# A change to a kernel

A Trainium2 kernel in raw Bass. Each change is traced through the code before it is run; then its result is given, and at the end why.

## The inputs

From the reference program:

~~~python
D_MODEL = 2048
BATCH = 1
SEQ = 256
DEPTH = 1
HEAD_DIM = 128
MOBA_HEADS = 8
MOBA_WIDTH = MOBA_HEADS * HEAD_DIM
MOBA_BLOCK = 256
MOBA_TOPK = 3
MOBA_Q_CHUNK = 16
DN_HEADS = 8
DN_WIDTH = DN_HEADS * HEAD_DIM
DN_CONV = 4
DN_CHUNK = 64
NORM_EPS = 1e-6
IN_SPLITS = (MOBA_WIDTH, MOBA_WIDTH, MOBA_WIDTH, MOBA_WIDTH,
             3 * DN_WIDTH, DN_WIDTH,
             DN_HEADS, DN_HEADS,
             D_MODEL, D_MODEL)
IN_WIDTH = sum(IN_SPLITS)
kernel_name = "moba_gated_deltanet_hybrid"
_drawn_inputs = setup_inputs
def setup_inputs(seed: int = 0) -> dict:
    key = jax.random.key(seed)
    ks = jax.random.split(key, 12)
    f32 = jnp.float32
    nrm = lambda k, shape, scale: jax.random.normal(k, shape, f32) * scale
    x = jax.random.normal(ks[0], (BATCH, SEQ, D_MODEL), f32)
    norm_gain = 1.0 + nrm(ks[1], (DEPTH, D_MODEL), 0.02)
    w_in = nrm(ks[2], (DEPTH, D_MODEL, IN_WIDTH), D_MODEL ** -0.5)
    conv_w = nrm(ks[3], (DEPTH, DN_CONV, 3 * DN_WIDTH), DN_CONV ** -0.5)
    a_log = jnp.log(jax.random.uniform(ks[4], (DEPTH, DN_HEADS), f32, 1.0, 16.0))
    dt = jnp.exp(jax.random.uniform(ks[5], (DEPTH, DN_HEADS), f32, math.log(1e-3), math.log(1e-1)))
    dt_bias = dt + jnp.log(-jnp.expm1(-dt))
    dn_norm_gain = 1.0 + nrm(ks[6], (DEPTH, HEAD_DIM), 0.02)
    w_branch_a = nrm(ks[7], (DEPTH, MOBA_WIDTH, D_MODEL), MOBA_WIDTH ** -0.5)
    w_branch_b = nrm(ks[8], (DEPTH, DN_WIDTH, D_MODEL), DN_WIDTH ** -0.5)
    w_out = nrm(ks[9], (DEPTH, D_MODEL, D_MODEL), D_MODEL ** -0.5)
    final_norm_gain = 1.0 + nrm(ks[10], (D_MODEL,), 0.02)
    return {"x": x, "norm_gain": norm_gain, "w_in": w_in, "conv_w": conv_w,
            "a_log": a_log, "dt_bias": dt_bias, "dn_norm_gain": dn_norm_gain,
            "w_branch_a": w_branch_a, "w_branch_b": w_branch_b, "w_out": w_out,
            "final_norm_gain": final_norm_gain}
def setup_inputs(seed=0):
    import zlib
    import numpy as np
    out = dict(_drawn_inputs(seed))
    spreads = {}
    factors = {'norm_gain': 4.98, 'dn_norm_gain': 8.0, 'final_norm_gain': 2.866}
    for name, (base, spread) in spreads.items():
        noise = np.random.default_rng([zlib.crc32(name.encode()), seed]).standard_normal(out[name].shape)
        drawn = base * np.exp(spread * noise) if base else spread * noise
        out[name] = __import__('jax').numpy.asarray(drawn.astype(out[name].dtype))
    for name, factor in factors.items():
        out[name] = (out[name] * factor).astype(out[name].dtype)
    return out
~~~

## The kernel

This version passes the check below. Parts that the changes do not touch are left out, as marked.

~~~python
from contextlib import ExitStack
import concourse.bass as bass
from concourse import mybir
ALU = mybir.AluOpType
ACT = mybir.ActivationFunctionType
AX_X = mybir.AxisListType.X
F32 = mybir.dt.float32
F32R = mybir.dt.float32r
P = 128
SEQ, D = 256, 2048
T = SEQ // P
KT = D // P
H = 8
W = H * P
CH = 512
# ... lines 16 to 30 left out
FIRST_O = FIRST_B + NC * BU
LEVELS = 6
# ... lines 33 to 45 stand in the diff
    ctx = ExitStack()
    with ctx:
        def sb(name, shape, dt=F32):
            return ctx.enter_context(nc.sbuf_tensor(name, shape, dt))
        def sem(name):
            return ctx.enter_context(nc.semaphore(name))
# ... lines 52 to 54 left out
        xt_hi = sb("xt_hi", [P, KT, SEQ], F32R)
        xt_lo = sb("xt_lo", [P, KT, SEQ], F32R)
        ya_hi = sb("ya_hi", [P, H, SEQ], F32R)
        ya_lo = sb("ya_lo", [P, H, SEQ], F32R)
        yb_hi = sb("yb_hi", [P, H, SEQ], F32R)
        yb_lo = sb("yb_lo", [P, H, SEQ], F32R)
# ... lines 61 to 66 left out
        alog = sb("alog", [P, H])
        dtb = sb("dtb", [P, H])
# ... lines 69 to 74 stand in the diff
        rx = sb("rx", [P, 6])
        fold = sb("fold", [4 * H, 2 * H])
        half = sb("half", [P, 4])
        tabs = sb("tabs", [P, H, C_ALL])
        hs = sb("hs", [P, C_ALL])
        ba = sb("ba", [P, T, 2 * H])
        sp = sb("sp", [P, 4, T, H])
        gl = sb("gl", [P, T, H])
        cum = sb("cum", [P, 2, T, H])
        dn_nat = sb("dn_nat", [P, T, CH])
        dn_z = sb("dn_z", [P, T, P])
        conv = sb("conv", [P, 3, SEQ])
        convs = sb("convs", [P, 3 * SEQ])
# ... lines 88 to 112 stand in the diff
        mo_nat = sb("mo_nat", [P, T, CH])
        mo_z = sb("mo_z", [P, T, P])
        moT = sb("moT", [P, 2, SEQ])
# ... lines 116 to 122 left out
        pj = [ctx.enter_context(nc.psum_tensor(f"pj{i}", [P, T, CH], F32)) for i in range(2)]
        dn_ps = ctx.enter_context(nc.psum_tensor("dn_ps", [P, 2 * CH], F32))
        mo_ps = ctx.enter_context(nc.psum_tensor("mo_ps", [P, 2 * CH], F32))
        A, B = dn_ps[:, 0:CH], dn_ps[:, CH:2 * CH]
        C, E = mo_ps[:, 0:CH], mo_ps[:, CH:2 * CH]
# ... lines 128 to 133 left out
        const_made, ident_made, const_step = sem("const_made"), sem("ident_made"), sem("const_step")
# ... lines 135 to 139 left out
        ba_done, ba_ready, beta_ready, tab_step, tab_act, g_ready = (sem(n) for n in (
            "ba_done", "ba_ready", "beta_ready", "tab_step", "tab_act", "g_ready"))
        cum_done, cum_ready, tabs_ready, tabs_pool = (sem(n) for n in (
            "cum_done", "cum_ready", "tabs_ready", "tabs_pool"))
# ... lines 144 to 146 left out
        dn_nat_ready, mo_nat_ready, gate_ready = sem("dn_nat_ready"), sem("mo_nat_ready"), sem("gate_ready")
        taps_ready, hs_ready, dec_done = sem("taps_ready"), sem("hs_ready"), sem("dec_done")
# ... lines 149 to 166 stand in the diff
        mo_z_ready, mo_turned, moT_ready, qk_done = (sem(n) for n in (
            "mo_z_ready", "mo_turned", "moT_ready", "qk_done"))
# ... lines 169 to 172 left out
        yaT_done, ya_hi_ready, ya_lo_ready = sem("yaT_done"), sem("ya_hi_ready"), sem("ya_lo_ready")
# ... lines 174 to 180 left out
        block = ctx.enter_context(nc.Block())
# ... lines 182 to 198 left out
        def _(sp):
# ... lines 200 to 253 left out
            for c in range(NC):
                chunk(w_out, c, OU, FIRST_O)
                if c == 0:
# ... lines 257 to 260 left out
                    sp.wait_ge(mT_done, 2 * NC)
                    sp.dma_start(gate[:, NC:NC + NC // 2, :, :].rearrange("p c t n -> p (c t n)"),
                                 final_gain.rearrange("(a n) -> a n", a=1).to_broadcast([P, D])
                                 ).then_inc(gain_landed, 16)
            n = (NC - 1) * CH
            for t, ready, count, cs in ((0, y_dve, 1, (0, n)), (0, y_dve, 2, (n, D)), (1, y_act, 1, (0, CH)),
                                        (1, y_dve, 3, (CH, n)), (1, y_dve, 4, (n, D))):
                sp.wait_ge(ready, count)
                src = last[:, t:t + 1, :] if cs[0] == n else gate[:, cs[0] // CH:cs[1] // CH, t, :]
                sp.dma_start(out[t * P:(t + 1) * P, cs[0]:cs[1]].rearrange("p (c n) -> p c n", n=CH),
                             src).then_inc(stored, 16)
            sp.wait_ge(stored, 16 * 5)
        @block.gpsimd
        def _(pool):
            pool.memset(ident[:, :], 0.0).then_inc(const_step, 1)
            pool.wait_ge(const_step, 1)
# ... lines 277 to 296 stand in the diff
                blocks = m.rearrange("p (b e c) -> p b e c", e=2, c=s)
                pool.memset(m, -1.0 if n == 0 else 1.0).then_inc(const_step, 1)
                done += 1
                pool.wait_ge(const_step, done)
                pool.affine_select(out=blocks, in_=blocks, compare_op=ALU.is_ge, fill=0.0, base=-1,
                                   pattern=[[0, P // (2 * s)], [1, 2], [0, s]], channel_multiplier=0).then_inc(const_step, 1)
                pool.wait_ge(const_step, done + 1)
                pool.affine_select(out=blocks, in_=blocks, compare_op=ALU.is_ge, fill=0.0, base=0,
                                   pattern=[[-2 * s, P // (2 * s)], [0, 2], [0, s]], channel_multiplier=1).then_inc(const_step, 1)
                pool.wait_ge(const_step, done + 2)
                pool.affine_select(out=blocks, in_=blocks, compare_op=ALU.is_ge, fill=0.0, base=s - 1,
                                   pattern=[[2 * s, P // (2 * s)], [0, 2], [0, s]], channel_multiplier=-1).then_inc(const_step, 1)
                done += 3
            for h in range(H):
                pool.memset(tabs[:, h, C_SLOPE:C_SLOPE + 1], 2.0 ** (-8.0 * (h + 1) / H) / SCALE).then_inc(tabs_pool, 1)
            pool.wait_ge(const_step, done)
            pool.memset(ysb[:, :, :, :], 0.0).then_inc(const_made, 1)
            def inv_sqrt(dst, src, n):
                return pool.tensor_tensor(dst, src, half[:, 0:n], ALU.pow)
            def output_norm(h):
                pool.wait_ge(o_mean, h + 1)
                inv_sqrt(ro[:, 1, :], ro[:, 0, :], T).then_inc(ro_ready, 1)
            def head(h, first):
                if not first:
                    output_norm(h - 1)
# ... lines 322 to 350 stand in the diff
            pool.wait_ge(tabs_pool, H)
            pool.wait_ge(tabs_ready, 3)
# ... lines 353 to 359 left out
            for c in range(NC - 1):
                for t in range(T):
                    pool.wait_ge(f_squared, T * c + t + 1)
                    g = gate[:, c, t, :]
                    pool.tensor_tensor(g, g, fg[:, c * CH:(c + 1) * CH], ALU.mult).then_inc(f_gained, 1)
            for t in range(T):
                pool.wait_ge(f_mean, t + 1)
                inv_sqrt(fr[:, 2, t:t + 1], fr[:, 1, t:t + 1], 1).then_inc(fr_ready, 1)
        @block.tensor
        def _(pe):
# ... lines 370 to 406 left out
            def first_unit():
# ... lines 408 to 412 left out
                for k in range(UK):
# ... lines 414 to 418 left out
                    for t in range(T):
# ... lines 420 to 423 left out
                        mm = pe.matmul(pj[0][:, t, :], xt_lo[:, k, tok], w_hi[:, 0, cs], start=False, stop=False)
# ... lines 425 to 427 left out
            def dn_step(s, h, first=False):
                if s == S_TURN:
# ... lines 430 to 432 left out
                    for p in range(3):
                        for t in range(T):
                            mm = pe.transpose(dn_ps[:, (p * T + t) * P:(p * T + t + 1) * P],
                                              dn_nat[:, t, p * P:(p + 1) * P], ident[:, :])
                    mm.then_inc(dn_turned, 1)
                if s == S_DEC:
                    pe.wait_ge(hs_ready, h + 1)
                    if not first:
                        pe.wait_ge(ya_ready, T * h)
                    for t in range(T):
# ... lines 443 to 469 stand in the diff
                        pe.wait_ge(x1_step, 2 * h + 2)
                    else:
                        pe.wait_ge(xsT_ready, LEVELS * h + n)
                    for t in range(T):
                        mm = pe.transpose(B[:, t * P:(t + 1) * P], xs[:, T + t, :], ident[:, :])
# ... lines 475 to 483 stand in the diff
                    for t in range(T):
                        mm = pe.matmul(packed(A, 0, n)[:, t], mt[:, n, t, :], x[:, t], start=True, stop=True)
                    mm.then_inc(y_done, 1)
                if s in S_XY:
                    n = S_XY.index(s)
                    pe.wait_ge(y_ready, LEVELS * h + n + 1)
                    xT = halves(xs[:, T:2 * T, :], n, 1)
# ... lines 491 to 514 stand in the diff
                        mm = pe.transpose(A[:, t * P:(t + 1) * P], yb[:, t, :], ident[:, :])
                    mm.then_inc(ybT_done, 1)
# ... lines 517 to 525 stand in the diff
                                              mo_nat[:, t, p * P:(p + 1) * P], ident[:, :])
# ... lines 527 to 532 stand in the diff
                    pe.wait_ge(prob_ready, T * h + T)
                    for i in range(3):
                        mm = pe.transpose(C[:, i * P:(i + 1) * P], prob[:, i * P:(i + 1) * P], ident[:, :])
                    mm.then_inc(pt_done, 1)
                if s == M_PV:
                    pe.wait_ge(pt_ready, h + 1)
                    v = [mo_nat[:, t, 2 * P:3 * P] for t in range(T)]
                    pe.matmul(E[:, 0:P], probT[:, 0:P], v[0], start=True, stop=True)
                    pe.matmul(E[:, P:2 * P], probT[:, P:2 * P], v[0], start=True, stop=False)
                    pe.matmul(E[:, P:2 * P], probT[:, 2 * P:3 * P], v[1], start=False, stop=True).then_inc(pv_done, 1)
                if s == M_YT:
                    pe.wait_ge(ya_ready, T * h + T)
                    for t in range(T):
                        mm = pe.transpose(C[:, t * P:(t + 1) * P], ya[:, t, :], ident[:, :])
                    mm.then_inc(yaT_done, 1)
            def beta_decay_inputs():
# ... lines 549 to 552 left out
                for k in range(KT):
                    pe.matmul(E[0:2 * n, 0:SEQ], wba_parts[:, k, :, :].rearrange("p e n -> p (e n)"), xt_hi[:, k, :],
                              start=(k == 0), stop=False)
                    mm = pe.matmul(E[0:n, 0:SEQ], wba_parts[:, k, 0, :], xt_lo[:, k, :], start=False, stop=(k == KT - 1))
# ... lines 557 to 671 left out
        def _(act):
# ... lines 673 to 694 left out
            def start_stats():
                act.wait_ge(wba_landed, 16)
                act.activation(wba_parts[:, :, 0, :], wba[:, :].rearrange("p (k n) -> p k n", k=KT),
                               ACT.Copy).then_inc(wba_hi_ready, 1)
                act.activation(gate[:, NC:NC + NC // 2, :, :].rearrange("p c t n -> p (c t n)"), x_sb[:, 0, :], ACT.Square,
                               accum_out=rx[:, 0:1]).then_inc(x_squared_act, 1)
            def tables():
                act.wait_ge(ba_done, 1)
                act.activation(baT[:, :], E[0:4 * H, 0:SEQ], ACT.Copy).then_inc(baT_ready, 1)
                act.wait_ge(rx_ready, 1)
                act.wait_ge(ba_turned, 1)
                for t in range(T):
                    act.activation(ba[:, t, :], C[:, t * 2 * H:(t + 1) * 2 * H], ACT.Copy,
                                   scale=rx[:, 4 + t:5 + t]).then_inc(ba_ready, 1)
                act.wait_ge(ba_ready, T)
                act.activation(ba[:, :, 0:H], ba[:, :, 0:H], ACT.Exp, scale=-1.0).then_inc(beta_exp, 1)
                act.wait_ge(tab_step, 2)
                act.activation(sp[:, 1, :, :], sp[:, 1, :, :], ACT.Exp).then_inc(tab_act, 1)
                act.wait_ge(small_landed, 48)
# ... lines 714 to 722 stand in the diff
                        act.wait_ge(rx_ready, 1)
                    if not first:
                        act.wait_ge(dn_turned, h)
                        act.wait_ge(dn_z_ready, h)
                    for t in range(T):
                        wait_chunk(act, t, 3 * h, UNITS * h + UNITS // 3 - 1)
# ... lines 729 to 737 stand in the diff
                    act.activation(convs[:, :], conv[:, :, :].rearrange("p a t -> p (a t)"), ACT.Silu).then_inc(convs_ready, 1)
# ... lines 739 to 764 stand in the diff
                if s in S_Y:
# ... lines 766 to 777 stand in the diff
                    for t in range(T):
                        act.activation(mt[:, 2, t, :], B[:, (1 + t) * P:(2 + t) * P], ACT.Square,
                                       accum_out=so[:, t:t + 1]).then_inc(o_squared, 1)
                if s == S_YT:
                    act.wait_ge(ybT_done, h + 1)
                    act.activation(yb_hi[:, bass.ds(h, 1), :].rearrange("p a n -> p (a n)"), A[:, 0:SEQ],
                                   ACT.Copy).then_inc(yb_hi_ready, 1)
            def mo_step(s, h, first=False):
                if s == M_TURN - 2:
# ... lines 787 to 789 left out
                    for t in range(T):
                        wait_chunk(act, t, 3 * h + 1, UNITS * h + 2 * UNITS // 3 - 1)
                        act.activation(mo_nat[:, t, :], pj[1][:, t, :], ACT.Copy,
                                       scale=rx[:, 4 + t:5 + t]).then_inc(mo_nat_ready, 1)
# ... lines 794 to 799 left out
                if s == M_EXP:
# ... lines 801 to 803 left out
                    act.activation(prob[:, 0:P], sm[:, 0:P], ACT.Exp, bias=mx[:, 0:1], scale=SCALE,
                                   accum_out=mx[:, 2:3]).then_inc(prob_ready, 1)
                    act.activation(prob[:, P:3 * P], sm[:, P:3 * P], ACT.Exp, bias=mx[:, 1:2], scale=SCALE,
                                   accum_out=mx[:, 3:4]).then_inc(prob_ready, 1)
# ... lines 808 to 810 left out
                if s == M_YT:
                    act.wait_ge(yaT_done, h + 1)
                    act.activation(ya_hi[:, bass.ds(h, 1), :].rearrange("p a n -> p (a n)"), C[:, 0:SEQ],
                                   ACT.Copy).then_inc(ya_hi_ready, 1)
            def gates(h, t):
                wait_chunk(act, t, 3 * h + 2, UNITS * h + UNITS - 1)
                act.activation(gate[:, bass.ds(h, 1), t, :].rearrange("p a n -> p (a n)"), pj[0][:, t, :],
                               ACT.Copy, scale=rx[:, 4 + t:5 + t]).then_inc(gate_ready, 1)
            def iteration(h, first):
                for s in range(SLOTS):
                    if first and s == 2 * XU - 6:
                        start_stats()
                    if first and s == 2 * XU - 1:
                        tables()
                    if not first:
                        dn_step(s + SLOTS, h - 1)
                    dn_step(s, h, first)
# ... lines 828 to 835 stand in the diff
                    if s % 2 == (1 if s >= SLOTS - 2 else 0) and not (first and n < XU):
                        split(n % RING, h * UNITS + n, (h * (UNITS // RING) + n // RING + 1) * 32)
# ... lines 838 to 840 left out
            def tail_split(n):
                if n < FIRST_O + NC * OU - RING:
                    split(n % RING, n, (n // RING + 1) * 32)
                else:
                    slot = n % RING
                    act.wait_ge(w_landed[slot], (n // RING + 1) * 32 - (16 if slot == 0 else 0))
                    act.activation(parts(n)[0], w_raw[:, slot, :], ACT.Copy).then_inc(hi_ready, 1)
# ... lines 848 to 885 left out
        def _(dve):
# ... lines 887 to 924 left out
            def tables():
# ... lines 926 to 930 left out
                dve.scalar_tensor_tensor(out=sp[:, 1, :, :], in0=sp[:, 0, :, :], scalar=-1.0, in1=sp[:, 0, :, :],
                                         op0=ALU.mult, op1=ALU.min).then_inc(tab_step, 1)
                dve.wait_ge(beta_exp, 1)
                dve.tensor_scalar(ba[:, :, 0:H], ba[:, :, 0:H], 1.0, None, ALU.add).then_inc(beta_ready, 1)
                dve.wait_ge(beta_ready, 1)
                dve.reciprocal(tabs[:, :, C_BETA:C_BETA + T].rearrange("p h t -> p t h"), ba[:, :, 0:H]).then_inc(beta_ready, 1)
                dve.wait_ge(tab_act, 3)
                dve.scalar_tensor_tensor(out=sp[:, 3, :, :], in0=sp[:, 0, :, :], scalar=0.0, in1=sp[:, 2, :, :],
                                         op0=ALU.max, op1=ALU.add).then_inc(tab_step, 1)
                dve.wait_ge(tab_step, 3)
                dve.scalar_tensor_tensor(out=gl[:, :, :], in0=sp[:, 3, :, :], scalar=-1.0,
                                         in1=alog[:, None, :].to_broadcast([P, T, H]), op0=ALU.mult,
                                         op1=ALU.mult).then_inc(g_ready, 1)
            def tables_cumulated():
                dve.wait_ge(cum_done, 1)
                c0 = C[:, 64:64 + T * H].rearrange("p (t h) -> p t h", t=T)
                dve.tensor_copy(cum[:, 0, :, :], c0).then_inc(cum_ready, 1)
                dve.wait_ge(cum_ready, 1)
# ... lines 949 to 962 stand in the diff
                        dve.wait_ge(dn_turned, h + 1)
                        dve.wait_ge(taps_ready, h + 1)
                        if not first:
                            dve.wait_ge(convs_ready, h)
                    for back in ((0, 1) if s == S_TURN else (2, 3)):
# ... lines 968 to 977 stand in the diff
                            if back == 0:
                                dve.tensor_scalar(conv[:, p, :], u_, tap, None, ALU.mult).then_inc(conv_step, 1)
                            else:
                                dve.wait_ge(conv_step, 12 * h + 3 * (back - 1) + p + 1)
# ... lines 982 to 1048 stand in the diff
                    for t in range(T):
                        dve.scalar_tensor_tensor(out=yb[:, t, :], in0=B[:, (1 + t) * P:(2 + t) * P], scalar=r[:, t:t + 1],
                                                 in1=dn_z[:, t, :], op0=ALU.mult, op1=ALU.mult).then_inc(yb_ready, 1)
                if s == S_YT:
                    dve.wait_ge(yb_hi_ready, h + 1)
                    hd = bass.ds(h, 1)
                    dve.tensor_tensor(yb_lo[:, hd, :], A[:, 0:SEQ].rearrange("p (a n) -> p a n", a=1),
                                      yb_hi[:, hd, :].bitcast(F32), ALU.subtract).then_inc(yb_lo_ready, 1)
            def mo_step(s, h, first=False):
                if s == M_QK:
# ... lines 1059 to 1062 left out
                    dve.scalar_tensor_tensor(out=sm[:, :], in0=far[:, :], scalar=hs[:, C_SLOPE:C_SLOPE + 1],
                                             in1=E[:, 0:3 * P], op0=ALU.mult, op1=ALU.add).then_inc(sm_ready, 1)
# ... lines 1065 to 1196 left out
~~~

## The check

Each version is built for the chip and then run in the instruction-level simulator with its race detector on. The run must end, and the outputs must be finite and agree with the reference within bounds. A version can fail by a data race, a semaphore race, a deadlock, NaN or inf, wrong values, a read of memory that it has not written, or a refusal by the build. The simulator fills memory that was never written with NaN and refuses most reads of bytes that still belong to an earlier tile.

## Change 1, to the kernel above

~~~diff
--- before.py
+++ after.py
@@ -33,13 +33,14 @@
 EPS = 1e-6
 SCALE = float(P) ** -0.5
 FAR = -1e30
-C_CONV, C_G, C_CUM, C_BETA, C_BEG, C_EG, C_DL, C_SLOPE, C_ALL = 0, 12, 14, 16, 18, 19, 20, 21, 22
+C_CONV, C_G, C_CUM, C_BETA, C_REST, C_SLOPE, C_ALL = 0, 12, 14, 16, 18, 19, 20
 XU = KT // UK
-S_TURN, S_DEC, S_NAT, S_BACK, S_KK = 18, 20, 24, 29, 31
-S_Y = [35, 39, 43, 47, 51, 54]
+S_TURN, S_DEC, S_KK = 18, 20, 24
+S_Y = [31, 35, 39, 43, 47, 51]
 S_XY = [y + 1 for y in S_Y]
 S_XT = [y - 1 for y in S_Y]
-S_U, S_S1, S_WS, S_O1, S_YT = 56, 58, 59, 60, 64
+S_Y0, S_R1, S_Y1, S_O, S_YT = 53, 55, 57, 59, 63
+Q00, Q01, K00, K01, Q11, K11 = range(6)
 M_TURN, M_QK, M_EXP, M_PT, M_PV, M_YT = 34, 37, 40, 42, 44, 47
 def build(nc, x, norm_gain, w_in, conv_w, a_log, dt_bias, dn_norm_gain, w_a, w_b, w_out,
           final_gain, out):
@@ -69,6 +70,7 @@
         ident = sb("ident", [P, P])
         ones = sb("ones", [P, P])
         causal = sb("causal", [P, P])
+        later = sb("later", [P, P])
         neg1 = sb("neg1", [P, P])
         levels = sb("levels", [P, LEVELS, P])
         far = sb("far", [P, 3 * P])
@@ -88,25 +90,18 @@
         baT = convs[0:4 * H, 2 * SEQ:3 * SEQ]
         rows = convs[:, 0:P]
         wba = conv[:, 0, :]
-        ss = sb("ss", [P, 4])
-        rn = sb("rn", [P, 2, 4])
-        dsub = sb("dsub", [P, T, P])
-        decay = sb("decay", [P, T, P])
-        tin = sb("tin", [P, T, 3, P])
-        qg1 = sb("qg1", [P, P])
-        kbg1 = sb("kbg1", [P, P])
-        kd0 = sb("kd0", [P, P])
+        ssk = sb("ssk", [P, T])
+        ssq = sb("ssq", [P, T])
+        kn = sb("kn", [P, 4, T])
+        qn = sb("qn", [P, T])
+        decay = sb("decay", [P, 3, P])
         vb = sb("vb", [P, T, P])
-        tT = sb("tT", [P, 7 * P])
-        lt = sb("lt", [P, T, P])
-        intra = sb("intra", [P, T, P])
+        kk = sb("kk", [P, 6, P])
         mt = sb("mt", [P, LEVELS, T, P])
         xs = sb("xs", [P, 2 * T, P])
         ysb = sb("ysb", [P, LEVELS, T, P])
-        u = sb("u", [P, T, P])
-        wT = sb("wT", [P, P])
-        s1 = sb("s1", [P, P])
-        vnew = sb("vnew", [P, P])
+        y = sb("y", [P, T, P])
+        r1 = sb("r1", [P, P])
         so = sb("so", [P, 2])
         ro = sb("ro", [P, 2, 2])
         yb = sb("yb", [P, T, P])
@@ -149,18 +144,15 @@
         dn_turned, conv_step, convs_ready, nat_done = (sem(n) for n in (
             "dn_turned", "conv_step", "convs_ready", "nat_done"))
         dn_z_ready, dn_zg_ready = sem("dn_z_ready"), sem("dn_zg_ready")
-        dsub_ready, dexp_ready, decay_ready = sem("dsub_ready"), sem("dexp_ready"), sem("decay_ready")
-        norm_squared, norm_eps, norm_ready = (sem(n) for n in (
-            "norm_squared", "norm_eps", "norm_ready"))
-        scaled_dve, scaled_act, scaled_pool = sem("scaled_dve"), sem("scaled_act"), sem("scaled_pool")
-        back_done, tT_act, tT_dve, kk_done = sem("back_done"), sem("tT_act"), sem("tT_dve"), sem("kk_done")
-        lt_ready, intra_ready, mt_ready = sem("lt_ready"), sem("intra_ready"), sem("mt_ready")
+        dsub_ready, dexp_ready = sem("dsub_ready"), sem("dexp_ready")
+        q_squared, k_squared, norm_eps, norm_inv, weight_ready, norm_ready, qn_ready = (sem(n) for n in (
+            "q_squared", "k_squared", "norm_eps", "norm_inv", "weight_ready", "norm_ready", "qn_ready"))
+        vb_ready, kk_done, kk_ready, mt_ready = sem("vb_ready"), sem("kk_done"), sem("kk_ready"), sem("mt_ready")
         x1_step, xT_turned = sem("x1_step"), sem("xT_turned")
         y_done, y_ready, xy_done, xs_ready, xsT_ready = (sem(n) for n in (
             "y_done", "y_ready", "xy_done", "xs_ready", "xsT_ready"))
-        u_done, u_ready, wT_ready, s1_done, s1_ready = (sem(n) for n in (
-            "u_done", "u_ready", "wT_ready", "s1_done", "s1_ready"))
-        ws_done, vnew_ready, o_done = sem("ws_done"), sem("vnew_ready"), sem("o_done")
+        y0_done, y0_ready, cross_done, r1_ready, y1_done, y1_ready, o_done = (sem(n) for n in (
+            "y0_done", "y0_ready", "cross_done", "r1_ready", "y1_done", "y1_ready", "o_done"))
         o_squared, o_mean, ro_ready, yb_ready = (sem(n) for n in (
             "o_squared", "o_mean", "ro_ready", "yb_ready"))
         ybT_done, yb_hi_ready, yb_lo_ready = sem("ybT_done"), sem("yb_hi_ready"), sem("yb_lo_ready")
@@ -277,20 +269,24 @@
             pool.affine_select(out=ident[:, :], in_=ident[:, :], compare_op=ALU.not_equal, fill=1.0, base=0,
                                pattern=[[-1, P]], channel_multiplier=1).then_inc(ident_made, 1)
             pool.memset(ones[:, :], 1.0).then_inc(const_step, 1)
-            pool.memset(half[:, :], -0.5).then_inc(const_step, 1)
-            pool.wait_ge(const_step, 3)
+            pool.memset(half[:, 0:2], -0.5).then_inc(const_step, 1)
+            pool.memset(half[:, 2:4], 0.5).then_inc(const_step, 1)
+            pool.memset(later[:, :], 0.0).then_inc(const_step, 1)
+            pool.wait_ge(const_step, 5)
+            pool.affine_select(out=later[:, :], in_=later[:, :], compare_op=ALU.is_ge, fill=FAR, base=0,
+                               pattern=[[1, P]], channel_multiplier=-1).then_inc(const_step, 1)
             pool.affine_select(out=causal[:, :], in_=ones[:, :], compare_op=ALU.is_ge, fill=0.0, base=0,
                                pattern=[[1, P]], channel_multiplier=-1).then_inc(const_step, 1)
             pool.iota(sm[:, 0:P], pattern=[[1, P]], base=0, channel_multiplier=-1,
                       allow_small_or_imprecise_dtypes=True).then_inc(const_step, 1)
             pool.iota(sm[:, P:3 * P], pattern=[[1, 2 * P]], base=-P, channel_multiplier=-1,
                       allow_small_or_imprecise_dtypes=True).then_inc(const_step, 1)
-            pool.wait_ge(const_step, 6)
+            pool.wait_ge(const_step, 9)
             pool.affine_select(out=far[:, 0:P], in_=sm[:, 0:P], compare_op=ALU.is_ge, fill=FAR, base=0,
                                pattern=[[-1, P]], channel_multiplier=1).then_inc(const_step, 1)
             pool.affine_select(out=far[:, P:3 * P], in_=sm[:, P:3 * P], compare_op=ALU.is_ge, fill=FAR, base=P,
                                pattern=[[-1, 2 * P]], channel_multiplier=1).then_inc(const_step, 1)
-            done = 8
+            done = 11
             for n in range(LEVELS + 1):
                 s = 1 << n
                 m = neg1[:, :] if n == 0 else levels[:, n - 1, :]
@@ -322,29 +318,23 @@
                 if not first:
                     pool.wait_ge(conv_step, 12 * h)
                     pool.wait_ge(sm_ready, h)
-                    pool.wait_ge(scaled_act, 3 * h)
-                    pool.wait_ge(scaled_dve, 3 * h)
+                    pool.wait_ge(dsub_ready, 3 * h)
+                    pool.wait_ge(weight_ready, h)
                 row = tabs[:, bass.ds(h, 1), :]
                 pool.tensor_copy(hs[:, 0:C_G], row[:, :, 0:C_G].rearrange("p a c -> p (a c)")).then_inc(taps_ready, 1)
                 if first:
-                    pool.wait_ge(tabs_ready, 8)
+                    pool.wait_ge(tabs_ready, 6)
                 pool.tensor_copy(hs[:, C_G:C_ALL], row[:, :, C_G:C_ALL].rearrange("p a c -> p (a c)")).then_inc(hs_ready, 1)
                 pool.wait_ge(dn_z_ready, h + 1)
                 pool.tensor_tensor(dn_z[:, :, :], dn_z[:, :, :],
                                    dn_gain[:, None, :].to_broadcast([P, T, P]), ALU.mult).then_inc(dn_zg_ready, 1)
                 pool.wait_ge(norm_eps, h + 1)
                 if not first:
-                    pool.wait_ge(scaled_dve, 3 * h)
-                inv_sqrt(rn[:, 1, :], rn[:, 0, :], 4).then_inc(norm_ready, 1)
-                pool.wait_ge(scaled_dve, 3 * h + 1)
-                if not first:
-                    pool.wait_ge(s1_done, h)
-                for dst, t, col in ((kd0, 0, C_DL), (kbg1, 1, C_BEG)):
-                    pool.tensor_tensor(dst[:, :], tin[:, t, 0, :], hs[:, col:col + 1].to_broadcast([P, P]),
-                                       ALU.mult).then_inc(scaled_pool, 1)
-                pool.wait_ge(lt_ready, h + 1)
+                    pool.wait_ge(vb_ready, T * h)
+                pool.tensor_tensor(kn[:, 3, :], kn[:, 0, :], half[:, 2:4], ALU.pow).then_inc(norm_ready, 1)
+                pool.wait_ge(kk_ready, T * (h + 1))
                 for n in range(LEVELS):
-                    pool.tensor_tensor(mt[:, n, :, :], lt[:, :, :],
+                    pool.tensor_tensor(mt[:, n, :, :], kk[:, K00:K11 + 1:K11 - K00, :],
                                        levels[:, n, None, :].to_broadcast([P, T, P]), ALU.mult).then_inc(mt_ready, 1)
             pool.wait_ge(rx_mean, 1)
             inv_sqrt(rx[:, 4:6], rx[:, 2:4], T).then_inc(rx_ready, 1)
@@ -443,27 +433,19 @@
                         mm = pe.matmul(E[:, t * P:(t + 1) * P], hs[:, C_G + t:C_G + t + 1].to_broadcast([P, P]),
                                        causal[:, :], start=True, stop=True)
                     mm.then_inc(dec_done, 1)
-                if s == S_NAT:
+                if s == S_KK:
                     pe.wait_ge(convs_ready, h + 1)
-                    for i in range(3 * T):
-                        mm = pe.transpose(dn_ps[:, i * P:(i + 1) * P], convs[:, i * P:(i + 1) * P], ident[:, :])
+                    qkv = convs[:, :].rearrange("p (a t n) -> p a t n", a=3, t=T)
+                    pe.matmul(A, qkv[:, 1, 0, :], convs[:, 0:2 * SEQ], start=True, stop=True)
+                    pe.matmul(B[:, 0:2 * P], qkv[:, 1, 1, :], qkv[:, 0:2, 1, :], start=True, stop=True).then_inc(kk_done, 1)
+                    if not first:
+                        pe.wait_ge(ya_lo_ready, h)
+                    for t in range(T):
+                        pe.transpose(C[:, t * P:(t + 1) * P], qkv[:, 2, t, :], ident[:, :])
+                    pe.wait_ge(dsub_ready, 3 * (h + 1))
+                    for t in range(T):
+                        mm = pe.transpose(E[:, t * P:(t + 1) * P], qkv[:, 0, t, :], ident[:, :])
                     mm.then_inc(nat_done, 1)
-                if s == S_BACK:
-                    pe.wait_ge(scaled_dve, 3 * h + 3)
-                    pe.wait_ge(scaled_act, 3 * h + 3)
-                    for t in range(T):
-                        for p in range(3):
-                            i = 3 * t + p
-                            pe.transpose(dn_ps[:, i * P:(i + 1) * P], tin[:, t, p, :], ident[:, :])
-                    pe.transpose(dn_ps[:, 6 * P:7 * P], qg1[:, :], ident[:, :]).then_inc(back_done, 1)
-                if s == S_KK:
-                    pe.wait_ge(tT_act, h + 1)
-                    pe.wait_ge(tT_dve, h + 1)
-                    for t in range(T):
-                        o = 3 * P * t
-                        mm = pe.matmul(A[:, 2 * P * t:2 * P * (t + 1)], tT[:, o:o + P], tT[:, o + P:o + 3 * P],
-                                       start=True, stop=True)
-                    mm.then_inc(kk_done, 1)
                 if s in S_XT:
                     n = S_XT.index(s)
                     if n == 0:
@@ -475,9 +457,6 @@
                     mm.then_inc(xT_turned, 1)
                 if s in S_Y:
                     n = S_Y.index(s)
-                    if n == 0:
-                        pe.wait_ge(lt_ready, h + 1)
-                        pe.wait_ge(intra_ready, h + 1)
                     pe.wait_ge(xs_ready, LEVELS * h + n + 1)
                     pe.wait_ge(mt_ready, LEVELS * h + n + 1)
                     x = halves(xs[:, 0:T, :], n, 0)
@@ -491,24 +470,20 @@
                     for t in range(T):
                         mm = pe.matmul(packed(B, T, n)[:, t], ysb[:, n, t, :], xT[:, t], start=True, stop=True)
                     mm.then_inc(xy_done, 1)
-                if s == S_U:
+                if s == S_Y0:
                     pe.wait_ge(xsT_ready, LEVELS * h + LEVELS)
-                    pe.wait_ge(scaled_pool, 2 * h + 2)
-                    for t in range(T):
-                        pe.matmul(A[:, t * P:(t + 1) * P], xs[:, T + t, :], vb[:, t, :], start=True, stop=True)
-                    pe.matmul(B[:, 3 * P:4 * P], kbg1[:, :], xs[:, T + 1, :], start=True, stop=True).then_inc(u_done, 1)
-                if s == S_S1:
-                    pe.wait_ge(u_ready, h + 1)
-                    pe.wait_ge(wT_ready, h + 1)
-                    pe.matmul(B[:, P:2 * P], intra[:, 0, :], u[:, 0, :], start=True, stop=True)
-                    pe.matmul(B[:, 0:P], kd0[:, :], u[:, 0, :], start=True, stop=True).then_inc(s1_done, 1)
-                if s == S_WS:
-                    pe.wait_ge(s1_ready, h + 1)
-                    pe.matmul(A[:, 3 * P:4 * P], wT[:, :], s1[:, :], start=True, stop=True).then_inc(ws_done, 1)
-                if s == S_O1:
-                    pe.wait_ge(vnew_ready, h + 1)
-                    pe.matmul(B[:, 2 * P:3 * P], tT[:, 6 * P:7 * P], s1[:, :], start=True, stop=False)
-                    pe.matmul(B[:, 2 * P:3 * P], intra[:, 1, :], vnew[:, :], start=False, stop=True).then_inc(o_done, 1)
+                    pe.matmul(A[:, 0:P], xs[:, T, :], vb[:, 0, :], start=True, stop=True).then_inc(y0_done, 1)
+                if s == S_R1:
+                    pe.wait_ge(y0_ready, h + 1)
+                    pe.matmul(B[:, P:2 * P], kk[:, Q00, :], y[:, 0, :], start=True, stop=True)
+                    pe.matmul(B[:, 0:P], kk[:, K01, :], y[:, 0, :], start=True, stop=True).then_inc(cross_done, 1)
+                if s == S_Y1:
+                    pe.wait_ge(r1_ready, h + 1)
+                    pe.matmul(A[:, P:2 * P], xs[:, T + 1, :], r1[:, :], start=True, stop=True).then_inc(y1_done, 1)
+                if s == S_O:
+                    pe.wait_ge(y1_ready, h + 1)
+                    pe.matmul(B[:, 2 * P:3 * P], kk[:, Q01, :], y[:, 0, :], start=True, stop=False)
+                    pe.matmul(B[:, 2 * P:3 * P], kk[:, Q11, :], y[:, 1, :], start=False, stop=True).then_inc(o_done, 1)
                 if s == S_YT:
                     pe.wait_ge(yb_ready, T * h + T)
                     for t in range(T):
@@ -517,9 +492,7 @@
             def mo_step(s, h, first=False):
                 if s == M_TURN:
                     pe.wait_ge(mo_nat_ready, T * h + T)
-                    pe.wait_ge(dsub_ready, T * h + T)
-                    if not first:
-                        pe.wait_ge(ya_lo_ready, h)
+                    pe.wait_ge(vb_ready, T * h + T)
                     for p in range(2):
                         for t in range(T):
                             mm = pe.transpose(C[:, (p * T + t) * P:(p * T + t + 1) * P],
@@ -527,6 +500,7 @@
                     mm.then_inc(mo_turned, 1)
                 if s == M_QK:
                     pe.wait_ge(moT_ready, h + 1)
+                    pe.wait_ge(q_squared, T * h + T)
                     pe.matmul(E[:, 0:P], moT[:, 0, 0:P], moT[:, 1, 0:P], start=True, stop=True)
                     pe.matmul(E[:, P:3 * P], moT[:, 0, P:2 * P], moT[:, 1, :], start=True, stop=True).then_inc(qk_done, 1)
                 if s == M_PT:
@@ -714,9 +688,6 @@
                 act.activation(alog[:, :], alog[:, :], ACT.Exp).then_inc(tab_act, 1)
                 act.wait_ge(tab_act, 2)
                 act.activation(sp[:, 2, :, :], sp[:, 1, :, :], ACT.Ln, bias=ones[:, 0:1]).then_inc(tab_act, 1)
-            def tables_cumulated():
-                act.wait_ge(cum_ready, 2)
-                act.activation(sp[:, 0:2, :, :], cum[:, :, :, :], ACT.Exp).then_inc(tab_act, 1)
             def dn_step(s, h, first=False):
                 if s == S_TURN - 2:
                     if first:
@@ -729,9 +700,9 @@
                         act.activation(dn_nat[:, t, :], pj[0][:, t, :], ACT.Copy,
                                        scale=rx[:, 4 + t:5 + t]).then_inc(dn_nat_ready, 1)
                 if s == S_DEC + 1:
-                    act.wait_ge(dsub_ready, T * h + T)
-                    act.activation(dsub[:, :, :], dsub[:, :, :], ACT.Exp).then_inc(dexp_ready, 1)
-                if s == S_NAT - 1:
+                    act.wait_ge(dsub_ready, 3 * (h + 1))
+                    act.activation(decay[:, :, :], decay[:, :, :], ACT.Exp).then_inc(dexp_ready, 1)
+                if s == S_KK - 1:
                     act.wait_ge(conv_step, 12 * h + 12)
                     if not first:
                         act.wait_ge(nat_done, h)
@@ -739,26 +710,20 @@
                     if not first:
                         act.wait_ge(yb_ready, T * h)
                     act.activation(dn_z[:, :, :], dn_nat[:, :, 3 * P:4 * P], ACT.Silu).then_inc(dn_z_ready, 1)
-                if s == S_NAT:
+                if s == S_KK:
                     act.wait_ge(nat_done, h + 1)
                     if not first:
-                        act.wait_ge(norm_eps, h)
-                    for i in range(2 * T):
-                        act.activation(mt[:, i // 2, i % 2, :], dn_ps[:, i * P:(i + 1) * P], ACT.Square,
-                                       accum_out=ss[:, i:i + 1]).then_inc(norm_squared, 1)
-                if s == S_NAT + 2:
-                    if not first:
-                        act.wait_ge(back_done, h)
-                    act.wait_ge(scaled_dve, 3 * h + 1)
-                    for t in range(T):
-                        act.activation(tin[:, t, 1, :], tin[:, t, 0, :], ACT.Copy,
-                                       scale=hs[:, C_BETA + t:C_BETA + t + 1]).then_inc(scaled_act, 1)
-                    act.wait_ge(scaled_dve, 3 * h + 2)
-                    act.activation(qg1[:, :], tin[:, 1, 2, :], ACT.Copy,
-                                   scale=hs[:, C_EG:C_EG + 1]).then_inc(scaled_act, 1)
-                if s == S_BACK:
-                    act.wait_ge(back_done, h + 1)
-                    act.activation(tT[:, 0:4 * P], dn_ps[:, 0:4 * P], ACT.Copy).then_inc(tT_act, 1)
+                        act.wait_ge(qn_ready, h)
+                    for t in range(T):
+                        act.activation(mt[:, 0, t, :], E[:, t * P:(t + 1) * P], ACT.Square,
+                                       accum_out=ssq[:, t:t + 1]).then_inc(q_squared, 1)
+                if s == S_KK + 2:
+                    act.wait_ge(norm_ready, h + 1)
+                    if not first:
+                        act.wait_ge(r1_ready, h)
+                    for t in range(T):
+                        act.activation(vb[:, t, :], C[:, t * P:(t + 1) * P], ACT.Copy,
+                                       scale=kn[:, 3, t:t + 1]).then_inc(vb_ready, 1)
                 if s in S_XT:
                     act.wait_ge(xT_turned, LEVELS * h + S_XT.index(s) + 1)
                     act.activation(xs[:, 0:T, :].rearrange("p t n -> p (t n)"), B[:, 0:T * P], ACT.Copy).then_inc(xs_ready, 1)
@@ -766,12 +731,15 @@
                     n = S_Y.index(s)
                     act.wait_ge(y_done, LEVELS * h + n + 1)
                     act.activation(halves(ysb[:, n, :, :], n, 0), packed(A, 0, n), ACT.Copy).then_inc(y_ready, 1)
-                if s == S_U:
-                    act.wait_ge(u_done, h + 1)
+                if s == S_Y0:
+                    act.wait_ge(y0_done, h + 1)
                     if not first:
                         act.wait_ge(o_done, h)
-                    act.activation(u[:, :, :].rearrange("p t n -> p (t n)"), A[:, 0:T * P], ACT.Copy).then_inc(u_ready, 1)
-                if s == S_O1:
+                    act.activation(y[:, 0, :], A[:, 0:P], ACT.Copy).then_inc(y0_ready, 1)
+                if s == S_Y1:
+                    act.wait_ge(y1_done, h + 1)
+                    act.activation(y[:, 1, :], A[:, P:2 * P], ACT.Copy).then_inc(y1_ready, 1)
+                if s == S_O:
                     act.wait_ge(o_done, h + 1)
                     if not first:
                         act.wait_ge(o_mean, h)
@@ -828,8 +796,6 @@
                     mo_step(s, h, first)
                     if s == SLOTS - 2:
                         gates(h, 0)
-                    if first and s == 2 * XU:
-                        tables_cumulated()
                     if s == SLOTS - 1:
                         gates(h, 1)
                     n = s // 2 + LEAD
@@ -949,14 +915,12 @@
                 dve.tensor_tensor(cum[:, 1, :, :], C[:, 128:128 + T * H].rearrange("p (t h) -> p t h", t=T),
                                   cum[:, 0, :, :], ALU.subtract).then_inc(cum_ready, 1)
                 dve.wait_ge(g_ready, 1)
+                dve.wait_ge(cum_ready, 2)
                 dve.tensor_copy(tabs[:, :, C_G:C_G + T].rearrange("p h t -> p t h"), gl[:, :, :]).then_inc(tabs_ready, 1)
                 dve.tensor_copy(tabs[:, :, C_CUM:C_CUM + T].rearrange("p h t -> p t h"),
                                 cum[:, 0, :, :]).then_inc(tabs_ready, 1)
-                dve.wait_ge(tab_act, 4)
                 dve.wait_ge(beta_ready, 2)
-                dve.tensor_copy(tabs[:, :, C_EG], sp[:, 0, 1, :]).then_inc(tabs_ready, 1)
-                dve.tensor_copy(tabs[:, :, C_DL], sp[:, 1, 0, :]).then_inc(tabs_ready, 1)
-                dve.tensor_tensor(tabs[:, :, C_BEG], sp[:, 0, 1, :], tabs[:, :, C_BETA + 1], ALU.mult).then_inc(tabs_ready, 1)
+                dve.tensor_copy(tabs[:, :, C_REST], cum[:, 1, 0, :]).then_inc(tabs_ready, 1)
             def dn_step(s, h, first=False):
                 if s in (S_TURN, S_DEC):
                     if s == S_TURN:
@@ -968,10 +932,13 @@
                         if back == 2:
                             dve.wait_ge(dec_done, h + 1)
                             if not first:
-                                dve.wait_ge(decay_ready, h)
-                            for t in range(T):
-                                dve.tensor_scalar(dsub[:, t, :], E[:, t * P:(t + 1) * P], hs[:, C_CUM + t:C_CUM + t + 1],
-                                                  0.0, ALU.subtract, ALU.min).then_inc(dsub_ready, 1)
+                                dve.wait_ge(kk_ready, T * h)
+                            for block, t in ((0, 0), (2, 1)):
+                                dve.scalar_tensor_tensor(out=decay[:, block, :], in0=E[:, t * P:(t + 1) * P],
+                                                         scalar=hs[:, C_CUM + t:C_CUM + t + 1], in1=later[:, :],
+                                                         op0=ALU.subtract, op1=ALU.add).then_inc(dsub_ready, 1)
+                            dve.tensor_scalar(decay[:, 1, :], E[:, P:2 * P], hs[:, C_REST:C_REST + 1],
+                                              0.0, ALU.add, ALU.min).then_inc(dsub_ready, 1)
                         for p in range(3):
                             tap = hs[:, C_CONV + 4 * p + 3 - back:C_CONV + 4 * p + 4 - back]
                             u_ = dn_ps[:, p * SEQ:(p + 1) * SEQ]
@@ -982,67 +949,65 @@
                                 dve.scalar_tensor_tensor(out=conv[:, p, back:SEQ], in0=u_[:, 0:SEQ - back], scalar=tap,
                                                          in1=conv[:, p, back:SEQ], op0=ALU.mult,
                                                          op1=ALU.add).then_inc(conv_step, 1)
-                if s == S_NAT:
-                    dve.wait_ge(norm_squared, 2 * T * (h + 1))
-                    if not first:
-                        dve.wait_ge(norm_ready, h)
-                    dve.tensor_scalar(rn[:, 0, :], ss[:, :], EPS, None, ALU.add).then_inc(norm_eps, 1)
-                    r = rn[:, 1, :]
-                    dve.wait_ge(norm_ready, h + 1)
-                    ps = dn_ps[:, 0:6 * P].rearrange("p (a t n) -> p a t n", a=3, t=T)
-                    if not first:
-                        dve.wait_ge(back_done, h)
-                        dve.wait_ge(scaled_pool, 2 * h)
-                        dve.wait_ge(u_done, h)
-                    dve.tensor_tensor(tin[:, :, 0, :], ps[:, 1], r[:, 2:4, None].to_broadcast([P, T, P]),
-                                      ALU.mult).then_inc(scaled_dve, 1)
-                    dve.scalar_tensor_tensor(out=tin[:, :, 2, :], in0=ps[:, 0], scalar=SCALE,
-                                             in1=r[:, 0:2, None].to_broadcast([P, T, P]), op0=ALU.mult,
-                                             op1=ALU.mult).then_inc(scaled_dve, 1)
-                    dve.tensor_tensor(vb[:, :, :], ps[:, 2], hs[:, C_BETA:C_BETA + 2, None].to_broadcast([P, T, P]),
-                                      ALU.mult).then_inc(scaled_dve, 1)
-                if s == S_BACK:
-                    dve.wait_ge(back_done, h + 1)
-                    if not first:
-                        dve.wait_ge(o_done, h)
-                    dve.tensor_copy(tT[:, 4 * P:7 * P], dn_ps[:, 4 * P:7 * P]).then_inc(tT_dve, 1)
-                    dve.wait_ge(dexp_ready, h + 1)
-                    dve.tensor_tensor(decay[:, :, :], dsub[:, :, :], causal[:, None, :].to_broadcast([P, T, P]),
-                                      ALU.mult).then_inc(decay_ready, 1)
                 if s == S_KK:
                     dve.wait_ge(kk_done, h + 1)
-                    dve.wait_ge(decay_ready, h + 1)
-                    if not first:
+                    if not first:
+                        dve.wait_ge(weight_ready, h)
+                        dve.wait_ge(norm_ready, h)
+                        dve.wait_ge(vb_ready, T * h)
+                    for t, own in ((0, A[:, K00 * P:(K00 + 1) * P]), (1, B[:, P:2 * P])):
+                        dve.tensor_tensor_reduce(xs[:, t, :], own, ident[:, :], 1.0, 0.0, ALU.mult, ALU.add,
+                                                 ssk[:, t:t + 1]).then_inc(k_squared, 1)
+                    dve.wait_ge(k_squared, T * (h + 1))
+                    dve.tensor_scalar(kn[:, 0, :], ssk[:, :], EPS, None, ALU.add).then_inc(norm_eps, 1)
+                    dve.wait_ge(norm_eps, h + 1)
+                    dve.reciprocal(kn[:, 1, :], kn[:, 0, :]).then_inc(norm_inv, 1)
+                    dve.wait_ge(norm_inv, h + 1)
+                    dve.tensor_tensor(kn[:, 2, :], kn[:, 1, :], hs[:, C_BETA:C_BETA + T], ALU.mult).then_inc(weight_ready, 1)
+                    dve.wait_ge(weight_ready, h + 1)
+                    dve.wait_ge(dexp_ready, h + 1)
+                    if not first:
+                        dve.wait_ge(o_done, h)
                         dve.wait_ge(mt_ready, LEVELS * h)
-                        dve.wait_ge(u_done, h)
-                    ps = A.rearrange("p (t a n) -> p t a n", t=T, a=2)
-                    dve.tensor_tensor(lt[:, :, :], ps[:, :, 0, :], decay[:, :, :], ALU.mult).then_inc(lt_ready, 1)
-                    dve.wait_ge(lt_ready, h + 1)
-                    dve.tensor_tensor(u[:, :, :], lt[:, :, :], neg1[:, None, :].to_broadcast([P, T, P]),
-                                      ALU.mult).then_inc(x1_step, 1)
+                    dve.scalar_tensor_tensor(
+                        out=kk[:, Q00:K01 + 1, :].rearrange("p (a b) n -> p a (b n)", a=2),
+                        in0=A.rearrange("p (a n) -> p a n", a=2), scalar=kn[:, 2, 0:1],
+                        in1=decay[:, None, 0:2, :].rearrange("p e b n -> p e (b n)").to_broadcast([P, 2, 2 * P]),
+                        op0=ALU.mult, op1=ALU.mult).then_inc(kk_ready, 1)
+                    dve.scalar_tensor_tensor(
+                        out=kk[:, Q11:K11 + 1, :], in0=B[:, 0:2 * P].rearrange("p (a n) -> p a n", a=2),
+                        scalar=kn[:, 2, 1:2], in1=decay[:, 2:3, :].to_broadcast([P, 2, P]),
+                        op0=ALU.mult, op1=ALU.mult).then_inc(kk_ready, 1)
+                if s == S_KK + 2:
+                    dve.wait_ge(kk_ready, T * (h + 1))
+                    dve.tensor_tensor(xs[:, 0:T, :], kk[:, K00:K11 + 1:K11 - K00, :],
+                                      neg1[:, None, :].to_broadcast([P, T, P]), ALU.mult).then_inc(x1_step, 1)
                     dve.wait_ge(x1_step, 2 * h + 1)
-                    dve.tensor_tensor(xs[:, T:2 * T, :], u[:, :, :], ident[:, None, :].to_broadcast([P, T, P]),
+                    if not first:
+                        dve.wait_ge(y1_done, h)
+                    dve.tensor_tensor(xs[:, T:2 * T, :], xs[:, 0:T, :], ident[:, None, :].to_broadcast([P, T, P]),
                                       ALU.add).then_inc(x1_step, 1)
-                    dve.tensor_tensor(intra[:, :, :], ps[:, :, 1, :], decay[:, :, :], ALU.mult).then_inc(intra_ready, 1)
+                    dve.wait_ge(q_squared, T * (h + 1))
+                    if not first:
+                        dve.wait_ge(o_mean, h)
+                    dve.tensor_scalar(qn[:, :], ssq[:, :], EPS, EPS * P, ALU.add, ALU.mult).then_inc(qn_ready, 1)
                 if s in S_XY:
                     n = S_XY.index(s)
                     dve.wait_ge(xy_done, LEVELS * h + n + 1)
                     xT = halves(xs[:, T:2 * T, :], n, 1)
                     dve.tensor_tensor(xT, xT, packed(B, T, n), ALU.subtract).then_inc(xsT_ready, 1)
-                if s == S_U:
-                    dve.wait_ge(u_done, h + 1)
-                    dve.tensor_copy(wT[:, :], B[:, 3 * P:4 * P]).then_inc(wT_ready, 1)
-                if s == S_S1:
-                    dve.wait_ge(s1_done, h + 1)
-                    dve.tensor_copy(s1[:, :], B[:, 0:P]).then_inc(s1_ready, 1)
-                if s == S_WS:
-                    dve.wait_ge(ws_done, h + 1)
-                    dve.tensor_tensor(vnew[:, :], u[:, 1, :], A[:, 3 * P:4 * P], ALU.subtract).then_inc(vnew_ready, 1)
-                if s == S_O1 + 1:
+                if s == S_R1:
+                    dve.wait_ge(cross_done, h + 1)
+                    if not first:
+                        dve.wait_ge(y1_done, h)
+                    dve.tensor_tensor(r1[:, :], vb[:, 1, :], B[:, 0:P], ALU.subtract).then_inc(r1_ready, 1)
+                if s == S_O + 1:
                     dve.wait_ge(o_squared, T * (h + 1))
+                    dve.wait_ge(qn_ready, h + 1)
                     if not first:
                         dve.wait_ge(ro_ready, h)
-                    dve.tensor_scalar(ro[:, 0, :], so[:, :], 1.0 / P, EPS, ALU.mult, ALU.add).then_inc(o_mean, 1)
+                    dve.scalar_tensor_tensor(out=ro[:, 0, :], in0=so[:, :], scalar=1.0 / P, in1=qn[:, :],
+                                             op0=ALU.mult, op1=ALU.add).then_inc(o_mean, 1)
                     dve.wait_ge(dn_zg_ready, h + 1)
                     dve.wait_ge(ro_ready, h + 1)
                     r = ro[:, 1, :]
~~~

### Trace

1. Hunks in order.
- Constants: `C_REST` replaces three table columns and `C_ALL` is 20. The slots are renumbered, and `Q00..K11` are indices 0 to 5.
- SBUF: `later`, `ssk`, `ssq`, `kn`, `qn`, `decay[P,3,P]`, `kk[P,6,P]`, `y` and `r1` replace `ss`, `rn`, `dsub`, `tin`, `tT`, `lt`, `intra`, `u`, `wT` and others. The net size shrinks.
- Semaphores: new `q_squared`, `k_squared`, `weight_ready`, `kk_ready`, `vb_ready`, `y0_*`, `y1_*` and so on.
- Pool constants: `half` in two parts, `later`, and new `const_step` counts.
- Pool `head`: reuse waits, square root of the key norm, and `mt` built from `kk`.
- Tensor: products into A and B, v transposes into C, q transposes into E, then the solve steps.
- Scalar: squares of E into `mt[:, 0]`, `vb` from C, `y`.
- Vector: tables, `decay`, `kk`, `xs`, `qn`, `r1`, `ro`.

2. Constants. The memsets of `ident`, `ones`, two `half` parts and `later` make 5, matching `wait_ge(const_step, 5)`. The selects for `later` and `causal` and two iotas make 9, and two `far` selects make 11, matching `done = 11`. `half[:, 0:2]` is -0.5 and every remaining `inv_sqrt` has n at most 2. `half[:, 2:4]` serves the new `pow` with 0.5. Counts agree.

3. Tables. Three earlier increments plus G, CUM and REST make 6, the new Pool wait. `C_REST` gets `cum[:, 1, 0, :]`, shape [P,H], after `cum_ready` 2. Columns 0-11 taps, 12-13 G, 14-15 CUM, 16-17 beta, 18 REST and 19 slope fill `hs` to 20. The removed exponentials have no reader left in the diff.

4. Is the algebra sound? With y_j = |k_j| v_j − Σ (k_j·k_l) w_l y_l and w = beta/(|k|²+eps), the system matches the delta rule. `kn[:, 3, :]` is |k| and `kn[:, 2, :]` is w. The q norm and scale cancel in the output norm, leaving eps·P·(ssq+eps), which is `qn`. `later` adds -1e30 below the causal line, so Exp gives zero. The block indices agree: A holds Q00, Q01, K00, K01 and B holds Q11, K11, and `kk[:, 2:6:3]` picks 2 and 5. `decay` 0, 1, 2 are own, cross, own. Values close.

5. Is E or C overwritten while read? The q transposes wait `dsub_ready, 3 * (h + 1)`, so the Vector engine has read E. The v transposes wait `ya_lo_ready, h`. Afterwards M_QK waits `q_squared` and M_TURN waits `vb_ready`, so Scalar reads of E and C precede the next writes. For the first head, C's table readers precede `hs_ready`, which the tensor engine waited for at S_DEC. Banks close.

6. Are A and B safe? The products wait `convs_ready`, which follows the twelve `conv_step` increments reading `dn_ps`. The first transpose into B waits `x1_step, 2h+2`, after `kk_ready`. The tail alternates: `y0_done`, `y0_ready`, `cross_done`, `r1_ready`, `y1_done`, `y1_ready`, `o_done`. Each write into A or B follows the preceding reader's semaphore.

7. Reuse by the next head. For h = 1, `kk` waits `o_done` 1 and `mt_ready` 6; `decay` waits `kk_ready` 2; `xs` upper half waits `y1_done` 1; `r1` waits `y1_done` 1; `vb` waits `r1_ready` 1; `qn` waits `o_mean` 1; `ssq` waits `qn_ready` 1; `kn[:, 3]` waits `vb_ready` 2. For h = 7 the same with 7 and its multiples. The scratch write `xs[:, t, :]` follows `kk_done`, issued after the previous head's tensor reads; the Trainium skill's TensorE page says matmuls complete in program order. `xs[:, 0:T]` is later rewritten after `k_squared`. These close.

8. Scratch in `mt`. The Scalar engine at S_KK waits `nat_done, h + 1` and then runs `act.activation(mt[:, 0, t, :], E[...], ACT.Square, accum_out=ssq...)` with `.then_inc(q_squared, 1)`. Pool writes the same bytes: `pool.wait_ge(kk_ready, T * (h + 1))` then `pool.tensor_tensor(mt[:, n, :, :], kk[...], levels...)`, n = 0 first. Which semaphore puts the square before Pool's write?

9. Trace h = 0. Tensor increments `kk_done` on the B product, before the C and E transposes. `nat_done` comes on the last E transpose. The Vector engine waits `kk_done` 1, `k_squared` 2, `norm_eps` 1, `norm_inv` 1, `weight_ready` 1 and `dexp_ready` 1, then makes `kk_ready` 2. `dexp_ready` is incremented by the Scalar instruction at S_DEC+1, earlier than the squares. None of these follows `nat_done` or `q_squared`.

10. Other Pool waits in `head`: `dn_z_ready, h + 1` is the Scalar Silu at S_KK-1, also before the squares; `norm_eps` comes from the Vector chain above; `vb_ready, T * h` is 0 or the previous head's. The Vector engine waits `q_squared` only at S_KK + 2, after `kk_ready`. `norm_ready` feeds Scalar after its squares, not Pool. The whole Pool `head` body is printed, as is the Vector body from `kk_done` to `kk_ready`, so no unseen wait lies in this chain.

11. So for every head the `mt[:, 0, 0:2, :]` write by Scalar and the write by Pool are unordered. The removed code squared into `mt` too, but there `norm_eps` waited on `norm_squared`, and `lt_ready` came later; moving the k norm to `k_squared` cut that path. If the square lands last, level 0 of the solve reads squared q instead of masked `kk`. Usual timing favours Scalar finishing first, but timing is not an order: the Trainium skill's architecture page says the engines run in parallel and synchronise only through semaphores. The Tensor read of `mt[:, 0]` waits `mt_ready` only, so it too may overlap the square.

12. The head's other scratch in `mt`, `mt[:, 2, t, :]` at S_O, closes: `o_squared` precedes `o_mean`, which the Vector engine issues before the next head's `kk_ready`.

13. Does a wait cycle come first? Pool's `output_norm(h-1)` needs `o_mean`, made before S_TURN of head h, and `nat_done` needs only `convs_ready`, `ya_lo_ready` and `dsub_ready`. No cycle appears. New operands keep one PSUM input per Vector instruction, and Pool touches only SBUF.

14. Weighing: steps 2 to 7, 12 and 13 leave nothing. The unordered writes of `mt[:, 0]` in steps 8 to 11 exist on head 0 under every schedule, and the race detector is forecast to report them. An operand refusal remains a smaller possibility.

Verdict before the run: it fails with a data race (chance of passing: 6 in 100).

### Result

The version failed with a data race.

~~~text
RaceCondition: Single-core race (core 0)
WRITE(mt) without proper synchronization with prior op WRITE(mt) which is Activation instruction #48, but this WRITE is only synchronized with Activation instructions through #47.
Prior Instruction I-2957 : ACT Activation wait:S[nat_done]>=1 out=[dt.float32@mt_set:[[1536, 128], [1, 128]], dt.float32@ssq_set:[[2, 128], [1, 1]]] in=[dt.float32@mo_ps_set+512:[[1024, 128], [1, 128]], 0, 1, 0] func=ActivationFunctionType.Square  update:S[q_squared]++1
Current Instruction I-788 :  PL TensorTensor wait:S[kk_ready]>=2 out=[dt.float32@mt_set:[[1536, 128], [1, 256]]] in=[dt.float32@kk_set+256:[[768, 128], [384, 2], [1, 128]], dt.float32@levels_set:[[768, 128], [0, 2], [1, 128]]] op=AluOpType.mult  update:S[mt_ready]++1
~~~

## Trying a fix

Steps 8 to 11 found this fault. I-2957 is Scalar's last square into mt[:, 0], Activation #48, signalled by q_squared; I-788 is Pool's level-0 write, which waits only kk_ready>=2 and is ordered through #47. Pool needs both squares of its head first.

~~~diff
--- before.py
+++ after.py
@@ -334,4 +334,5 @@
                 pool.tensor_tensor(kn[:, 3, :], kn[:, 0, :], half[:, 2:4], ALU.pow).then_inc(norm_ready, 1)
                 pool.wait_ge(kk_ready, T * (h + 1))
+                pool.wait_ge(q_squared, T * (h + 1))
                 for n in range(LEVELS):
                     pool.tensor_tensor(mt[:, n, :, :], kk[:, K00:K11 + 1:K11 - K00, :],
~~~

Each head makes T q_squared increments, so T * (h + 1) puts both squares before Pool writes mt. The squares need nat_done and the previous qn_ready, neither of which waits for this head's mt_ready, so no cycle appears. The mt[:, 2] scratch already closes through o_mean. No storage is added. What remains is a fault in later reuse or in the values that the first race hid. Chance of passing: 88 in 100.

The patched version passed the check.

The pass confirms that the `q_squared` wait orders each head's squares before Pool's writes and brings no deadlock; the patched version was not run on a chip. It cures the fault, giving up the overlap of Pool's masking with the q transposes and squares. A scratch target for the squares that nothing else uses at that time should also serve. "Scalar's last square" is false: the message's offsets are those of t = 0, the first square.

## Why change 1 failed

Two engines may write the same bytes only when a semaphore orders them: the Trainium skill's architecture page says engines synchronize only through semaphores and calls unsynced access a real hazard. Before change 1, `dve.wait_ge(norm_squared, 2 * T * (h + 1))` stood ahead of `norm_eps`, `lt_ready` and Pool's write, so the squares were covered. A chip is exposed too: a late square would replace the masked matrix (not run).

The trace in hindsight. The forecast before the run of change 1 was right, and steps 8 to 11 decided it. Step 9's "None" recounts correctly for the first head. Step 10's list of Pool's other waits is incomplete: it leaves out `tabs_ready, 6` on the first head and, on later heads, `o_mean`, `conv_step`, `sm_ready`, `dsub_ready` and `weight_ready` at the previous head's counts. None of them follows this head's squares, so its conclusion stands. Step 9 orders the Scalar Exp before the squares and so does not mistake `dexp_ready` for cover.

The pass of the patched version supports the closings in steps 2 to 7, 12 and 13 in the simulator, operand legality included; it does not settle them for a chip. Step 3 leaned partly on left-out lines for the first table increments, and step 5 for the early readers of C.

Step 11's last sentence is false: at the first `S_Y` slot the tensor engine waits `xs_ready` as well as `mt_ready`, and Scalar increments `xs_ready` with an instruction that comes after the squares in its own order, so that read does not overlap them. The forecast does not rest on it, since the two writes stay unordered.

To carry over. When a change moves a semaphore chain onto another source, check each access that the old chain had ordered against the other accesses to the same bytes, discarded outputs included, such as the elementwise result beside an `accum_out`.
